# A change to a kernel

A Trainium2 kernel in raw Bass. Each change is traced through the code before it is run; then its result is given, and at the end why.

## The inputs

From the reference program:

~~~python
D_MODEL = 1024
BATCH = 1
SEQ = 512
DEPTH = 1
DEC_BATCH = 8
DEC_SEQ = 1
PAST_LEN = 2048
PAGE_SIZE = 128
HEAD_DIM = 64
N_HEADS = D_MODEL // HEAD_DIM
N_KV = 4
HPG = N_HEADS // N_KV
CMP_STRIDE = 16
CMP_BLOCK = 2 * CMP_STRIDE
CMP_HIDDEN = HEAD_DIM
SEL_BLOCK = 64
N_SELECT = 16
WINDOW = 512
Q_BLOCK = 128
S5_WIDTH = D_MODEL // 2
S5_CH = 16
S5_GROUPS = S5_WIDTH // S5_CH
S5_STATE = 64
D_FF = 4 * D_MODEL
D_Q = N_HEADS * HEAD_DIM
D_KV = N_KV * HEAD_DIM
D_IN = D_Q + 6 * D_KV + 3 * N_HEADS + S5_WIDTH + 2 * D_MODEL
SPLITS = [D_Q, D_Q + 6 * D_KV, D_Q + 6 * D_KV + 3 * N_HEADS, D_Q + 6 * D_KV + 3 * N_HEADS + S5_WIDTH]
EPS = 1e-6
NEG = -1e30
FORCE = 1e4
WIN_CACHE = min(WINDOW, PAST_LEN)
N_PAGES = PAST_LEN // PAGE_SIZE
N_PHYS = DEC_BATCH * N_PAGES + max(1, (DEC_BATCH * N_PAGES) // 4)
kernel_name = 'nsa_s5_gated_hybrid_step'
~~~

The reference program's inputs, by name, type and shape:

~~~text
x_prompt: float32 [1, 512, 1024]
x_sample: float32 [8, 1, 1024]
cache_kv_cmp: float32 [160, 128, 2, 4, 64]
cache_kv_slc: float32 [160, 128, 2, 4, 64]
state_kv_win: float32 [8, 512, 2, 4, 64]
state_s5: float32 [8, 32, 64, 2]
page_table: int32 [8, 16]
norm_mix_pre: float32 [1024]
norm_mix_post: float32 [1024]
norm_mlp_pre: float32 [1024]
norm_mlp_post: float32 [1024]
w_in: float32 [1024, 5168]
cmp_pe_k: float32 [32, 64]
cmp_w1_k: float32 [32, 64, 64]
cmp_w2_k: float32 [64, 64]
cmp_pe_v: float32 [32, 64]
cmp_w1_v: float32 [32, 64, 64]
cmp_w2_v: float32 [64, 64]
s5_a_re: float32 [32, 64]
s5_a_im: float32 [32, 64]
s5_log_dt: float32 [32]
s5_b_re: float32 [32, 64, 16]
s5_b_im: float32 [32, 64, 16]
s5_c_re: float32 [32, 16, 64]
s5_c_im: float32 [32, 16, 64]
s5_d: float32 [512]
s5_w_glu: float32 [512, 512]
s5_b_glu: float32 [512]
w_branch_nsa: float32 [1024, 1024]
w_branch_s5: float32 [512, 1024]
w_out: float32 [1024, 1024]
w_mlp_up: float32 [1024, 4096]
w_mlp_down: float32 [4096, 1024]
~~~

## The kernel

This version passes the check below. Parts that the changes do not touch are left out, as marked.

~~~python
from contextlib import ExitStack
import numpy as np
import concourse.bass as bass
from concourse import mybir
ALU = mybir.AluOpType
ACT = mybir.ActivationFunctionType
AX = mybir.AxisListType.X
F32 = mybir.dt.float32
BF16 = mybir.dt.bfloat16
I32 = mybir.dt.int32
P = 128
D = 1024
KD = D // P
T = 512
TT = T // P
NB = 8
NT = T + NB
HALF = NT // 2
PAGE = 128
N_PAGES = 16
N_PHYS = 160
NG, HPG, DH = 4, 4, 64
NH = NG * HPG
KVW = 2 * NG * DH
STRIDE = 16
NCH = N_PAGES * PAGE // STRIDE
NC = NCH - 1
NCP = T // STRIDE - 1
SELB = 64
NSEL = 33
TOPK = 16
WIN = 512
G5, N5, C5 = 32, 64, 16
NST = G5 // 2
FF = 4096
KF = FF // P
EPS = 1e-6
NEG = -1e30
FORCE = 1e4
C_KV = 1024
C_GN = C_KV + 3 * KVW
C_U = C_GN + 3 * NH
C_GM = C_U + 512
TWO_PI = 2.0 * np.pi
RND = 12582912.0
SLOT = 4096
NS = 3
CO_ID = 0
CO_MASK = CO_ID + P
CO_CMASK = CO_MASK + P
CO_ROWV = CO_CMASK + TT * NCP
CO_HSUM = CO_ROWV + TT
CO_HSUMT = CO_HSUM + 32
CO_BM = CO_HSUMT + P
CO_BMT = CO_BM + NB
CO_HM = CO_BMT + P
CO_ROW = CO_HM + NH
CO_GM16 = CO_ROW + 2
CO_PG = CO_GM16 + 4 * NB
CO_N = CO_PG + 4
# ... lines 61 to 78 left out
    j = np.arange(NSEL)
    tie = np.broadcast_to((j[None, :] < j[:, None]).astype(np.float32), (32, NSEL, NSEL)).copy()
    return c, tie
def stream_plan():
    plan = [("win", (C_U, 512), 1, 0)]
    plan += [("win", (C_KV + KVW * c, 512), 1, 0) for c in range(3)]
    plan += [("win", (C_GN, 3 * NH), 1, 0)]
    plan += [("q", (p,), 8, 0) for p in (1, 0)]
    plan += [("cmp", (NB, 0), 4, 0)]
    for b in range(NB):
        plan += [("cmp", (b, half), 0, 2) for half in range(2)]
    for q in range(4):
        plan += [("kpage", (q, bh), 8, 8) for bh in range(2)]
    plan += [("winrows", (0, bh), 4, 0) for bh in range(2)]
    for bh in range(2):
        plan += [("winrows", (1, bh), 4, 0)]
        plan += [("vpage", (q, bh), 16, 0) for q in range(4)]
    plan += [("glu", (), 1, 0)]
    plan += [("mix", (m,), 7, 0) for m in range(KD)]
    plan += [("out", (m,), 1, 0) for m in range(2)]
    plan += [("up", (m,), 1, 0) for m in range(KF // 4)]
    plan += [("down", (m,), 1, 0) for m in range(KD)]
    return plan
PLAN = stream_plan()
SLAB = {(k, a): n for n, (k, a, _, _) in enumerate(PLAN)}
def landed_counts(who):
    counts, total = [], [0] * NS
    for n, entry in enumerate(PLAN):
        total[n % NS] += 16 * entry[2 + who]
        counts.append(total[n % NS])
    return counts
LANDED = [landed_counts(0), landed_counts(1)]
def projection_units():
    u_tiles = [("gemm", ("win", (C_U, 512)), m, P, ("u", m)) for m in range(4)]
# ... lines 113 to 128 left out
HEAD_UNITS, REST_UNITS = projection_units()
N_UNITS_A = len(HEAD_UNITS) + len(REST_UNITS)
SLOT_AFTER = [i for i, unit in enumerate(REST_UNITS)
              if 5 <= i < 20 and i % 2 or unit == ("gemm", ("win", (C_GN, 3 * NH)), 0, 3 * NH, ("gn",))
              or unit[0] == "gemm" and unit[4][0] == "q"][:NST]
KV_TILES = [(c, m) for c in range(3) for m in range(4)]
def build(nc, a):
    with ExitStack() as ctx:
        def sb(name, shape, dt=F32):
            return ctx.enter_context(nc.sbuf_tensor(name, shape, dt))
        def sem(name):
            return ctx.enter_context(nc.semaphore(name))
# ... lines 141 to 144 left out
        hT = sb("hT", [P, KD, NT])
        QO = sb("QO", [P, 2 * KD * NT])
        KVU = sb("KVU", [P, 12 * NT])
        kvs = sb("kvs", [NB, 3 * KVW])
        R = sb("R", [P, 17920])
# ... lines 150 to 158 left out
        def tiny(n):
            used[0] += n
            assert used[0] <= 1696
            return small[:, used[0] - n:used[0]]
# ... lines 163 to 168 left out
        ssq, rstd = tiny(5), tiny(5)
        epsb = tiny(1)
        sqm = tiny(5 * KD).rearrange("p (t m) -> p t m", t=5)
# ... lines 172 to 184 left out
        PS = ctx.enter_context(nc.psum_tensor("PS", [P, 8, 512], F32))
# ... lines 186 to 201 left out
        yg_ready = sem("yg_ready")
        ssq_ready = sem("ssq_ready")
        root_ready = sem("root_ready")
        xn_ready = sem("xn_ready")
        xnt_full = sem("xnt_full")
        xnt_free = sem("xnt_free")
        pair_full = sem("pair_full")
        pair_free = sem("pair_free")
# ... lines 210 to 271 left out
        gain_in = sem("gain_in")
        x2_in = sem("x2_in")
        x1_ready = sem("x1_ready")
        f_ready = sem("f_ready")
        tie_in = sem("tie_in")
        od_ready = sem("od_ready")
        pcp_ready = sem("pcp_ready")
        vz_ready = sem("vz_ready")
# ... lines 280 to 288 left out
        BBT = R[:, 0:4096].rearrange("p (r i c) -> p r i c", r=2, i=NST)
        CCT = R[:, 4096:8192].rearrange("p (r i c) -> p r i c", r=2, i=NST)
        BBP = R[:, 8192:12288].rearrange("p (r i c) -> p r i c", r=2, i=NST)
        CCP = R[:, 12288:16384].rearrange("p (r i c) -> p r i c", r=2, i=NST)
        TAB = R[:, 8192:16384].rearrange("p (s r i t) -> p s r i t", s=2, r=2, i=4)
        WK = R[:, 16384:16896]
        STO = QO[0:9, KD * NT:KD * NT + 4096].rearrange("p (i c r) -> p i c r", i=NST, r=2)
# ... lines 296 to 301 left out
        BAS = KVU[:, 4 * NT:4 * NT + 2048].rearrange("p (r i t) -> p r i t", r=2, i=NST)
        BAK = R[:, 16896:17920].rearrange("p (r i t) -> p r i t", r=2, i=NST // 2)
# ... lines 304 to 308 left out
        XT = QO[:, KD * NT:KD * NT + 4096].rearrange("p (s c) -> p s c", s=8)
        w1c = R[:, 1536:3584].rearrange("p (k s h) -> p k s h", k=2, s=8)
        w2 = R[:, 3584:3648]
        SH = R[:, 3680:4192]
        PRE = R[:, 4192:4704]
        GEL = R[:, 4704:5216]
# ... lines 315 to 317 left out
        ROWST = R[:, 9824:9824 + 6144].rearrange("p (w c) -> p w c", w=3)
        QP = R[:, 9824:10336].rearrange("p (q b c) -> p q b c", q=2, b=NB)
        SA = R[:, 11872:13921]
        SW = R[:, 13921:14434]
        SC = R[:, 14434:14563]
        IMP = R[0:32, 14564:14697]
        SSEL = R[0:32, 14700:14733]
        SELX = R[:, 14740:14773]
        GH = R[:, 14780:14828]
        CMPA = R[0:32, 14828:15917].rearrange("p (j i) -> p j i", j=NSEL)
        CMPB = R[0:32, 1536:2625].rearrange("p (j i) -> p j i", j=NSEL)
        TIE = R[0:32, 2625:3714].rearrange("p (j i) -> p j i", j=NSEL)
        PTA = R[:, 1536:4096].rearrange("p (g c) -> p g c", c=P)
        PTN = R[0:NB, 4096:4352].rearrange("p (r c) -> p r c", r=2)
        PTC = R[:, 4352:4480]
        PNB = R[:, 4480:4496].rearrange("p (r b) -> p r b", r=2)
        OD = R[:, 4496:5008].rearrange("p (x d) -> p x d", d=DH)
        OS = R[:, 5008:5136].rearrange("p (b d) -> p b d", d=DH)
        KCZ = R[:, 16672:16796].rearrange("p (q j n) -> p q j n", q=2, j=2)
        PP = R[:, 9824:11872].rearrange("p (s r c) -> p s r c", s=2, r=2)
        PTP = R[:, 11872:13920].rearrange("p (s k c) -> p s k c", s=2, k=2)
        VZ = R[:, 0:1024].rearrange("p (g h d) -> p g h d", g=NG, h=HPG)
        PTPC = [R[:, c:c + 512].rearrange("p (g c) -> p g c", g=NG) for c in (14784, 15296, 15808, 1024)]
        PCF = R[:, 5216:5216 + TT * NH * 32].rearrange("p (t h n) -> p t h n", t=TT, h=NH)
        PCP = PCF[:, :, :, 0:NCP]
# ... lines 343 to 348 left out
        x1 = QO[:, 0:5 * D].rearrange("p (t d) -> p t d", d=D)
        xn2 = QO[:, 5 * D:7 * D].rearrange("p (s d) -> p s d", s=2)
        gain = QO[:, 7 * D:8 * D]
        sqj = KVU[:, 5 * D:5 * D + 5 * P].rearrange("p (t c) -> p t c", t=5)
        fT = R[:, 0:KF * NT].rearrange("p (k t) -> p k t", t=NT)
        def slab(n):
            return stream[:, n % NS, :]
        def slab_page(arg, x, keys):
            b = 2 * (x // 4) + arg[1] if keys else 4 * arg[1] + x // 4
            return b * N_PAGES + 4 * arg[0] + x % 4
        def wait_slab(eng, n):
            if PLAN[n][2]:
                eng.wait_ge(slab_in[n % NS], LANDED[0][n])
            if PLAN[n][3]:
                eng.wait_ge(rows_in[n % NS], LANDED[1][n])
        def pair(u):
            return PS[:, 2 * (u % 2):2 * (u % 2) + 2, :]
        def halves(ap):
            return ap.rearrange("p (h t) -> p h t", h=2)
        UA = N_UNITS_A
        U_GLU = UA
        U_MIX = U_GLU + 4
        U_OUT = U_MIX + 4 * KD
        U_UP = U_OUT + 2 * KD
        U_DOWN = U_UP + KF
        CB = [NB] + list(range(NB))
        CW = [(0, NB, 0, kind) for kind in range(2)]
        CW += [(1 + b, b, half, kind) for b in range(NB) for half in range(2) for kind in range(2)]
        KR = [(q, 2 * jj + bh, p) for q in range(5) for bh in range(2) for p in range(2) for jj in range(4)]
        TASKS = [(t, p, h, r, 2 if t < 2 else 1) for t in range(TT) for p in range(2)
                 for h in range(0, HPG, 2 if t < 2 else 1) for r in range(2)]
        NTK = len(TASKS)
        R_SE, R_IMP, R_SEL, R_SA = 9, 14, 30, 73
        R_CS = [34 + 10 * t for t in range(TT)]
        R_CE = [r + 5 for r in R_CS]
        PT_BANK = (5, 6, 7, 5, 6, 7, 5, 6, 7, 5)
        V_STEPS = [(kind, bh, q) for bh in range(2) for kind, q in
                   [("own", 0), ("win", 0)] + [("page", q) for q in range(4)]]
        V_AT = {1 + 4 * i: step for i, step in enumerate(V_STEPS)}
        def softmaxes(n):
            nx = TASKS[n][4]
            return [(nx * j + x, x, j, 256 * x) for x in range(nx) for j in range(2)]
        def score_block(n, j, c0):
            t = TASKS[n][0]
            return PS[:, 2 * (n % 2) + j, c0:c0 + P * (t + 1)]
        def scale_probs(eng, n, i, x, j, c0):
            t, p, h, r, nx = TASKS[n]
            col = 3 * ((2 * p + j) * HPG + h + x) + 1 + r
            k = 4 * (n % 2) + i
            S = PP[:, n % 2, j, c0:c0 + P * (t + 1)]
            return eng.tensor_scalar(S, S, ainv[:, k:k + 1], gtm[:, t, col:col + 1], ALU.mult, ALU.mult)
        def blocks(n, ap, w):
            if TASKS[n][4] == 1:
                return ap[:, 0:w].unsqueeze(1)
            return ap.rearrange("p (x c) -> p x c", x=2)[:, :, 0:w]
        def out_block(n):
            t, p, h, r, nx = TASKS[n]
            return oT[:, 4 * p + h:4 * p + h + nx, P * t:P * t + P]
        OUT_ORDER = [("g", 0)]
# ... lines 408 to 412 left out
        def _(sp):
            sp.dma_start(consts[:, :], a["consts"]).then_inc(consts_in, 16)
            def par(dst, src):
                sp.dma_start(dst, src, allow_slow_non_contiguous=True).then_inc(par_in, 16)
# ... lines 417 to 437 left out
            def compression_weights():
                sp.wait_ge(bu_full, NST)
                for k, kv in enumerate("kv"):
                    w1 = a[f"cmp_w1_{kv}"].rearrange("(f q s) (e i) h -> f q i (s e) h", f=2, q=4, e=2)
                    pe_ = a[f"cmp_pe_{kv}"].rearrange("(f q s) (e i) -> q i f (s e)", f=2, q=4, e=2)
                    for q in range(4):
                        for f in range(2):
                            col = 64 * (f ^ k)
                            sp.dma_start(w1c[32 * q:32 * q + 32, k, :, col:col + 64], w1[f, q]).then_inc(w1_in, 16)
                            sp.dma_start(peT[32 * q:32 * q + 32, k, f], pe_[q, :, f],
                                         allow_slow_non_contiguous=True).then_inc(w1_in, 16)
                    sp.dma_start(w2[64 * k:64 * k + 64, :], a[f"cmp_w2_{kv}"]).then_inc(w1_in, 16)
            for n, (kind, arg, count, _) in enumerate(PLAN):
# ... lines 451 to 456 left out
                S = slab(n)
# ... lines 458 to 494 left out
                elif kind == "mix":
                    c0 = arg[0] * P
                    dst = S[:, 0:3 * D].rearrange("p (w k c) -> p w k c", w=3, c=P)
                    for w in range(2):
                        sp.dma_start(dst[:, w], wq[:, :, C_GM + w * D + c0:C_GM + w * D + c0 + P]).then_inc(done, 16)
                    wn = a["w_branch_nsa"].rearrange("(q j h d) c -> q j d h c", q=2, j=2, h=HPG)
                    for q in range(2):
                        for j in range(2):
                            sp.dma_start(dst[64 * j:64 * j + 64, 2, 4 * q:4 * q + 4, :],
                                         wn[q, j][:, :, c0:c0 + P]).then_inc(done, 16)
                    sp.dma_start(S[:, 3 * D:3 * D + 512].rearrange("p (k c) -> p k c", c=P),
                                 a["w_branch_s5"].rearrange("(k p) c -> p k c", p=P)[:, :, c0:c0 + P]
                                 ).then_inc(done, 16)
                elif kind == "out":
                    sp.dma_start(S.rearrange("p (k c) -> p k c", c=512),
                                 a["w_out"].rearrange("(k p) c -> p k c", p=P)[:, :, 512 * arg[0]:512 * arg[0] + 512]
                                 ).then_inc(done, 16)
                elif kind == "up":
                    sp.dma_start(S.rearrange("p (k c) -> p k c", c=512),
                                 a["w_mlp_up"].rearrange("(k p) c -> p k c", p=P)[:, :, 512 * arg[0]:512 * arg[0] + 512]
                                 ).then_inc(done, 16)
                elif kind == "down":
                    sp.dma_start(S.rearrange("p (k c) -> p k c", c=P),
                                 a["w_mlp_down"].rearrange("(k p) c -> p k c", p=P)[:, :, P * arg[0]:P * arg[0] + P]
                                 ).then_inc(done, 16)
        ROWS = [P] * TT + [NB]
        N_PAR = 8
        NORM_UNITS = [(t, half) for t in range(5) for half in range(2)]
        @block.gpsimd
        def _(pool):
            n_ch = [0]
            def link(ins):
                n_ch[0] += 1
                ins.then_inc(pool_ch, 1)
                pool.wait_ge(pool_ch, n_ch[0])
            for r, name in enumerate(("s5_b_re", "s5_b_im")):
                for g in range(2):
                    pool.dma_start(bld[64 * g:64 * g + 64, r, :, :], a[name].rearrange("(i g) n c -> g n i c", g=2)[g],
                                   allow_slow_non_contiguous=True).then_inc(bld_in, 16)
            nc.gpsimd.memset(R[:, 8192:12288], 0.0).then_inc(zero_ready, 1)
            nc.gpsimd.memset(R[:, 12288:16384], 0.0).then_inc(zero_ready, 1)
            pool.wait_ge(unit_ready, 1)
            def extend(out_r, out_i, in_r, in_i, u_r, u_i, wk):
                nc.gpsimd.tensor_tensor(out_r, in_r, u_r, ALU.mult)
                link(nc.gpsimd.tensor_tensor(wk, in_i, u_i, ALU.mult))
                link(nc.gpsimd.tensor_tensor(out_r, out_r, wk, ALU.subtract))
                nc.gpsimd.tensor_tensor(out_i, in_r, u_i, ALU.mult)
                link(nc.gpsimd.tensor_tensor(wk, in_i, u_r, ALU.mult))
                link(nc.gpsimd.tensor_tensor(out_i, out_i, wk, ALU.add))
            def square(to, of):
                (vr, vi), (xr, xi) = to, of
                nc.gpsimd.tensor_tensor(tp0, xi, xi, ALU.mult)
                link(nc.gpsimd.tensor_tensor(tp1, xr, xi, ALU.mult))
                link(nc.gpsimd.tensor_tensor(vr, xr, xr, ALU.mult))
                nc.gpsimd.tensor_tensor(vr, vr, tp0, ALU.subtract)
                link(nc.gpsimd.tensor_tensor(vi, tp1, tp1, ALU.add))
# ... lines 551 to 585 left out
            for n, (kind, arg, _, count) in enumerate(PLAN):
# ... lines 587 to 597 left out
                for x in range(1, 16, 2):
                    at = slab_page(arg, x, kind == "kpage")
                    pool.indirect_dma_start(dst[:, x, :], None, slc_rows, bass.IndirectOffsetOnAxis(
                        ap=row_kv[:, at:at + 1], axis=0)).then_inc(rows_in[n % NS], 16)
            pool.wait_ge(xt_used, len(KR))
            link(nc.gpsimd.memset(VZ, 0.0))
            for hh in range(HPG):
                nc.gpsimd.tensor_copy(VZ[32 * hh:32 * hh + 32, :, hh, :],
                                      vc[0:32, NB, :].rearrange("p (g d) -> p g d", g=NG)).then_inc(vz_ready, 1)
                pool.wait_ge(vz_ready, hh + 1)
            for n in range(NTK):
                if n == 24:
                    pool.dma_start(a["kv_win_sample"][:, 0:WIN - 1].rearrange("b t k g d -> b (t k g d)"),
                                   a["state_kv_win"][:, 1:WIN].rearrange("b t k g d -> b (t k g d)")
                                   ).then_inc(copies, 16)
                pool.wait_ge(as_rec, n + 1)
                for i, x, j, c0 in softmaxes(n):
                    if j == 0:
                        ins = scale_probs(nc.gpsimd, n, i, x, j, c0)
                ins.then_inc(as_p, 1)
            pool.wait_ge(copies, 16)
        @block.scalar
        def _(act):
            n_ch = [0]
            def link(ins):
                n_ch[0] += 1
                ins.then_inc(act_ch, 1)
                act.wait_ge(act_ch, n_ch[0])
            def root(c0, c1, rows):
                return nc.scalar.activation(ssq[0:rows, c0:c1], ssq[0:rows, c0:c1], ACT.Sqrt, scale=1.0 / D,
                                            bias=epsb[0:rows, :])
            def rms(src, junk_, ready):
                for t, r in enumerate(ROWS):
                    ready(t)
                    link(nc.scalar.activation(junk_[0:r, :], src[0:r, t, :], ACT.Square,
                                              accum_out=ssq[0:r, t:t + 1]))
                    root(t, t + 1, r).then_inc(root_ready, 1)
            act.wait_ge(eps_ready, 1)
            rms(xtm, junk, lambda t: act.wait_ge(x_in[t], 16))
# ... lines 637 to 723 left out
            def xt_evac(r, w):
                act.wait_ge(xt_full, r + 1)
                if r >= 8:
                    act.wait_ge(xt_used, r - 7)
                bank = 6 + r % 2
                nc.scalar.activation(XT[:, r % 8, 0:w], PS[:, bank, 0:w], ACT.Copy).then_inc(xt_ready, 1)
            def gelu(k, b):
                w = 4 * (NC if b < NB else NCP)
                act.wait_ge(pre_ready, k + 1)
                if k:
                    act.wait_ge(l2_full, k)
                nc.scalar.activation(GEL[:, 0:w], PRE[:, 0:w], ACT.Gelu_apprx_tanh).then_inc(gelu_ready, 1)
# ... lines 736 to 817 left out
            def out_units(base, stage, which):
                for i, (kind, m) in enumerate(OUT_ORDER):
                    u = base + i
                    if kind == "g":
                        act.wait_ge(pair_full, u + 1)
                    pr = pair(u)
                    if kind == "g":
                        ins = nc.scalar.activation(halves(stage[:, m % 2, :]), pr[:, :, 0:HALF], ACT.Copy)
                    else:
                        act.wait_ge(yg_ready, KD * which + m + 1)
                        act.wait_ge(pair_free, u)
                        for t in range(TT):
                            nc.scalar.activation(sqj[:, t, :], pr[:, 0, P * t:P * t + P], ACT.Square,
                                                 accum_out=sqm[:, t, m:m + 1])
                        ins = nc.scalar.activation(sqj[0:NB, TT, :], pr[0:NB, 1, 0:P], ACT.Square,
                                                   accum_out=sqm[0:NB, TT, m:m + 1])
                    ins.then_inc(pair_free, 1)
                act.wait_ge(ssq_ready, which + 1)
                root(0, TT, P)
                root(TT, TT + 1, NB).then_inc(root_ready, 1)
            out_units(U_OUT, zo, 0)
            rms(x1, R[:, 0:D], lambda t: act.wait_ge(x1_ready, t + 1))
            act.dma_start(gain, a["norm_mlp_post"].rearrange("(o d) -> o d", o=1).to_broadcast([P, D])
                          ).then_inc(gain_in, 16)
            for m in range(KF):
                u = U_UP + m
                act.wait_ge(pair_full, u + 1)
                nc.scalar.activation(halves(fT[:, m, :]), pair(u)[:, :, 0:HALF], ACT.Relu).then_inc(pair_free, 1)
            out_units(U_DOWN, hT, 1)
            for t in range(5):
                act.wait_ge(x1_ready, 6 + t)
                if t < TT:
                    act.dma_start(a["y_prompt"][0, P * t:P * t + P, :], x1[:, t, :]).then_inc(stores, 16)
                else:
                    act.dma_start(a["y_sample"].rearrange("b o d -> (b o) d"), x1[0:NB, TT, :]).then_inc(stores, 16)
            act.wait_ge(stores, 16 * 8)
        @block.vector
        def _(dve):
            n_ch = [0]
            def link(ins):
                n_ch[0] += 1
                ins.then_inc(dve_ch, 1)
                dve.wait_ge(dve_ch, n_ch[0])
            V = nc.vector
            V.memset(epsb, EPS).then_inc(eps_ready, 1)
            dve.wait_ge(consts_in, 16)
            def pre_norm(first, src, dst, gains, roots, make=None):
                def evac(t):
                    for half in range(2):
                        v = first + 2 * t + half
                        w = ROWS[t]
                        dve.wait_ge(xnt_full, v + 1)
                        V.tensor_tensor(hT[:, 4 * half:4 * half + 4, P * t:P * t + w],
                                        PS[:, 4 + v % 4, 0:4 * w].rearrange("p (k c) -> p k c", k=4),
                                        gains[:, 4 * half:4 * half + 4].unsqueeze(2).to_broadcast([P, 4, w]),
                                        ALU.mult).then_inc(xnt_free, 1)
                if make:
                    make(0)
                for t, r in enumerate(ROWS):
                    if make and t + 1 < len(ROWS):
                        make(t + 1)
                    dve.wait_ge(root_ready, roots + t + 1)
                    link(V.reciprocal(rstd[0:r, t:t + 1], ssq[0:r, t:t + 1]))
                    if t >= 2:
                        dve.wait_ge(xnt_full, first + 2 * (t - 1))
                    V.tensor_scalar(dst[0:r, t % 2, :], src[0:r, t, :], rstd[0:r, t:t + 1], None,
                                    ALU.mult).then_inc(xn_ready, 1)
                    if t:
                        evac(t - 1)
                evac(4)
# ... lines 888 to 925 left out
            CR, CI = (x.unsqueeze(2).to_broadcast([P, NST, C5]) for x in (cor, coi))
# ... lines 927 to 939 left out
            def y_evac(q):
                dve.wait_ge(y_full, q + 1)
                V.scalar_tensor_tensor(uT[:, q, 0:T], uT[:, q, 0:T], s5d[:, q:q + 1], PS[:, 6, 0:T],
                                       ALU.mult, ALU.add)
                V.scalar_tensor_tensor(uT[:, q, T:NT], uT[:, q, T:NT], s5d[:, q:q + 1], PS[:, 7, 0:NB],
                                       ALU.mult, ALU.add).then_inc(y_free, 1)
# ... lines 946 to 948 left out
            AR, AI, NI = (x.unsqueeze(2).to_broadcast([P, NST, NB]) for x in (abr, abi, nabi))
# ... lines 950 to 1076 left out
            def selected(q):
                dve.wait_ge(s_full, q + 1)
                link(V.tensor_tensor(SA[:, 512 * q:512 * q + 512].rearrange("p (j t) -> p j t", t=SELB),
                                     PS[:, q, :].rearrange("p (j t) -> p j t", t=SELB),
                                     SELX[:, 8 * q:8 * q + 8].unsqueeze(2).to_broadcast([P, 8, SELB]), ALU.add))
                link(V.reduce_max(pmx[:, q:q + 1], SA[:, 512 * q:512 * q + 512 + (q == 3)], AX))
# ... lines 1083 to 1141 left out
            for n in range(NTK + 2):
                if n < NTK:
# ... lines 1144 to 1146 left out
                    S = PS[:, bank:bank + 2, :]
                    if nx == 2:
                        S = S.rearrange("p j (x c) -> p (j x) c", x=2)
                    D_ = S[:, :, P * t:P * t + P]
# ... lines 1151 to 1191 left out
            for m in range(KD):
                dve.wait_ge(pair_free, U_MIX + 4 * m + 4)
                A, B, N_, S_ = (mxb[:, m % 2, w, :] for w in range(4))
# ... lines 1195 to 1197 left out
            def post_norm(which, base, roots):
                dve.wait_ge(gain_in, 16 * (which + 1))
                for i, (kind, m) in enumerate(OUT_ORDER):
                    if kind == "t":
                        dve.wait_ge(pair_full, base + i + 1)
                        pr, c = pair(base + i), slice(P * m, P * m + P)
                        V.tensor_tensor(ytm[0:NB, TT, c], pr[0:NB, 1, 0:P], gain[0:NB, c], ALU.mult)
                        V.tensor_tensor(ytm[:, 0:TT, c], pr[:, 0, :].rearrange("p (t c) -> p t c", t=TT),
                                        gain[:, c].unsqueeze(1).to_broadcast([P, TT, P]),
                                        ALU.mult).then_inc(yg_ready, 1)
                dve.wait_ge(pair_free, base + len(OUT_ORDER))
                V.tensor_reduce(ssq[:, 0:TT], sqm[:, 0:TT, :], AX, ALU.add)
                V.tensor_reduce(ssq[0:NB, TT:5], sqm[0:NB, TT:5, :], AX, ALU.add).then_inc(ssq_ready, 1)
                dve.wait_ge(root_ready, roots + 1)
                V.reciprocal(rstd[:, 0:TT], ssq[:, 0:TT])
                link(V.reciprocal(rstd[0:NB, TT:5], ssq[0:NB, TT:5]))
                def add(t):
                    r = ROWS[t]
                    V.scalar_tensor_tensor(x1[0:r, t, :], ytm[0:r, t, :], rstd[0:r, t:t + 1], x1[0:r, t, :],
                                           ALU.mult, ALU.add).then_inc(x1_ready, 1)
                return add
            add = post_norm(0, U_OUT, 5)
            dve.wait_ge(x2_in, 32)
            pre_norm(10, x1, xn2, gT[:, 1, :], 6, add)
            for m in range(KF):
                dve.wait_ge(pair_free, U_UP + m + 1)
                V.tensor_tensor(fT[:, m, :], fT[:, m, :], fT[:, m, :], ALU.mult).then_inc(f_ready, 1)
            add = post_norm(1, U_DOWN, 11)
            for t in range(5):
                add(t)
        @block.tensor
        def _(pe):
            M = nc.tensor.matmul
            def tp(out, in_, rows=P):
                return nc.tensor.transpose(out, in_, ident[0:rows, 0:rows])
            def norm_transposes(first, src):
                for v0, (t, half) in enumerate(NORM_UNITS):
                    v = first + v0
                    r = ROWS[t]
                    pe.wait_ge(xn_ready, first // 2 + t + 1)
                    if v >= 4:
                        pe.wait_ge(xnt_free, v - 3)
                    for k in range(4):
                        ins = tp(PS[:, 4 + v % 4, r * k:r * k + r],
                                 src[0:r, t % 2, P * (4 * half + k):P * (4 * half + k) + P], r)
                    ins.then_inc(xnt_full, 1)
            def open_pair(u):
                if u >= 2:
                    pe.wait_ge(pair_free, u - 1)
            def gemm(u, lhs, rhs, w=P):
                n = len(lhs)
                for hf in range(2):
                    for k in range(n):
                        ins = M(pair(u)[0:w, hf, 0:HALF], lhs[k], rhs[k][:, HALF * hf:HALF * hf + HALF],
                                start=(k == 0), stop=(k == n - 1))
                return ins
            def back(u, src, w=P):
                for t in range(TT):
                    tp(pair(u)[:, 0, w * t:w * t + w], src[0:w, P * t:P * t + P], w)
                return tp(pair(u)[0:NB, 1, 0:w], src[0:w, T:NT], w)
# ... lines 1258 to 1264 left out
            def projection(u, unit):
# ... lines 1266 to 1268 left out
                if kind == "gemm":
# ... lines 1270 to 1273 left out
                    S = slab(n)[:, 0:KD * width].rearrange("p (k c) -> p k c", c=width)
# ... lines 1275 to 1383 left out
            def layer2(k):
                n = NC if CB[k] < NB else NCP
                pe.wait_ge(gelu_ready, k + 1)
                M(PS[0:64, 2 * (k % 2), 0:4 * n], w2[0:64, :], GEL[0:64, 0:4 * n], start=True, stop=True)
                for g in range(4):
                    ins = M(PS[0:n, 2 * (k % 2) + 1, 64 * g:64 * g + 64], GEL[64:128, n * g:n * g + n], w2[64:128, :],
                            start=True, stop=True)
                ins.then_inc(l2_full, 1)
# ... lines 1392 to 1408 left out
            def key_t(r):
# ... lines 1410 to 1414 left out
                S = slab(n).rearrange("p (b g c) -> p b g c", b=4, g=4)
# ... lines 1416 to 1423 left out
            def key_s(r0):
                pe.wait_ge(xt_ready, r0 + 4)
                if r0 == 64:
                    pe.wait_ge(sc_max, 1)
                for r in range(r0, r0 + 4):
                    q, b, p = KR[r]
                    jj, bh = b // 2, b % 2
                    M(PS[32 * jj:32 * jj + 32, q, :], QP[:, p, b, :], XT[:, r % 8, :],
                      start=(bh == 0 and p == 0), stop=(bh == 1 and p == 1)).then_inc(xt_used, 1)
                if r0 % 16 == 12:
                    pe.wait_ge(xt_used, r0 + 4)
                    pe.sem_inc(s_full, 1)
# ... lines 1436 to 1460 left out
            def scores(n):
                t, p, h, r, nx = TASKS[n]
                if n >= 2:
                    pe.wait_ge(as_exp, n - 1)
                for i, x, j, c0 in softmaxes(n):
                    ins = M(score_block(n, j, c0), qT[64 * j:64 * j + 64, 4 * p + h + x, P * t:P * t + P],
                            kT[64 * j:64 * j + 64, 2 * r + p, 0:P * (t + 1)], start=True, stop=True)
                ins.then_inc(as_full, 1)
# ... lines 1469 to 1520 left out
            def rows_of(b):
                return PS[32 * (b % 4):32 * (b % 4) + NH, 4, 256 * (b // 4):256 * (b // 4) + 256]
            def decode_values(kind, bh, q):
# ... lines 1524 to 1535 left out
                S = slab(n).rearrange("p (b g c) -> p b g c", b=4, g=4)
# ... lines 1537 to 1568 left out
            S = slab(n)[:, 0:2048].rearrange("p (k c) -> p k c", k=4)
# ... lines 1570 to 1579 left out
            for m in range(KD):
                n = SLAB[("mix", (m,))]
                wait_slab(pe, n)
                S = slab(n)[:, 0:3 * D].rearrange("p (w k c) -> p w k c", w=3, c=P)
# ... lines 1584 to 1598 left out
            def out_units(base, key, kt, per, src, stage):
                for i, (kind, m) in enumerate(OUT_ORDER):
                    u = base + i
                    open_pair(u)
                    if kind == "g":
                        n = SLAB[(key, (m // per,))]
                        wait_slab(pe, n)
                        S = slab(n).rearrange("p (k c) -> p k c", k=kt)
                        c = P * (m % per)
                        ins = gemm(u, [S[:, k, c:c + P] for k in range(kt)], [src[:, k, :] for k in range(kt)])
                        ins.then_inc(pair_full, 1)
                        if m % per == per - 1:
                            pe.wait_ge(pair_full, u + 1)
                            pe.sem_inc(slab_used, 1)
                    else:
                        back(u, stage[:, m % 2, :]).then_inc(pair_full, 1)
            pe.wait_ge(mix_ready, KD)
            out_units(U_OUT, "out", KD, 4, mT, zo)
            norm_transposes(10, xn2)
            pe.wait_ge(xnt_free, 20)
            for m in range(KF):
                u = U_UP + m
                open_pair(u)
                n = SLAB[("up", (m // 4,))]
                wait_slab(pe, n)
                S = slab(n).rearrange("p (k c) -> p k c", k=KD)
                c = P * (m % 4)
                ins = gemm(u, [S[:, k, c:c + P] for k in range(KD)], [hT[:, k, :] for k in range(KD)])
                ins.then_inc(pair_full, 1)
                if m % 4 == 3:
                    pe.wait_ge(pair_full, u + 1)
                    pe.sem_inc(slab_used, 1)
            pe.wait_ge(f_ready, KF)
            out_units(U_DOWN, "down", KF, 1, fT, hT)
INPUTS = ["x_prompt", "x_sample", "cache_kv_cmp", "cache_kv_slc", "state_kv_win", "state_s5", "page_table",
          "norm_mix_pre", "norm_mix_post", "norm_mlp_pre", "norm_mlp_post", "w_in",
          "cmp_pe_k", "cmp_w1_k", "cmp_w2_k", "cmp_pe_v", "cmp_w1_v", "cmp_w2_v",
          "s5_a_re", "s5_a_im", "s5_log_dt", "s5_b_re", "s5_b_im", "s5_c_re", "s5_c_im", "s5_d", "s5_w_glu",
          "s5_b_glu", "w_branch_nsa", "w_branch_s5", "w_out", "w_mlp_up", "w_mlp_down"]
KVS = (2, NG, DH)
OUTPUTS = [("y_prompt", (1, T, D)), ("y_sample", (NB, 1, D)),
# ... lines 1640 to 1643 left out
def kernel(**inputs):
# ... lines 1645 to 1651 left out
    for name, v in given.items():
        arrays[f"in_{name}"] = v
        aps[name] = nc.dram_tensor(f"in_{name}", v.shape, mybir.dt.from_np(v.dtype), kind="ExternalInput").ap()
    for name, shape in OUTPUTS:
        aps[name] = nc.dram_tensor(f"out_{name}", shape, F32, kind="ExternalOutput").ap()
# ... lines 1657 to 1660 left out
~~~

## The check

Each version is built for the chip and then run in the instruction-level simulator with its race detector on. The run must end, and the outputs must be finite and agree with the reference within bounds. A version can fail by a data race, a semaphore race, a deadlock, NaN or inf, wrong values, a read of memory that it has not written, or a refusal by the build. The simulator fills memory that was never written with NaN and refuses most reads of bytes that still belong to an earlier tile.

## Change 1, to the kernel above

~~~diff
--- before.py
+++ after.py
@@ -79,6 +79,8 @@
     j = np.arange(NSEL)
     tie = np.broadcast_to((j[None, :] < j[:, None]).astype(np.float32), (32, NSEL, NSEL)).copy()
     return c, tie
+MLP_SEQ = [("up", 0), ("up", 1), ("down", 0), ("up", 2), ("down", 1), ("up", 3), ("down", 2), ("down", 3)]
+MLP = [(kind, c, x) for kind, c in MLP_SEQ for x in range(4)]
 def stream_plan():
     plan = [("win", (C_U, 512), 1, 0)]
     plan += [("win", (C_KV + KVW * c, 512), 1, 0) for c in range(3)]
@@ -96,8 +98,7 @@
     plan += [("glu", (), 1, 0)]
     plan += [("mix", (m,), 7, 0) for m in range(KD)]
     plan += [("out", (m,), 1, 0) for m in range(2)]
-    plan += [("up", (m,), 1, 0) for m in range(KF // 4)]
-    plan += [("down", (m,), 1, 0) for m in range(KD)]
+    plan += [(kind, (c, h), 1, 0) for kind, c in MLP_SEQ for h in range(2)]
     return plan
 PLAN = stream_plan()
 SLAB = {(k, a): n for n, (k, a, _, _) in enumerate(PLAN)}
@@ -273,6 +274,16 @@
         x2_in = sem("x2_in")
         x1_ready = sem("x1_ready")
         f_ready = sem("f_ready")
+        th_ready = sem("th_ready")
+        tf_ready = sem("tf_ready")
+        ws_ready = sem("ws_ready")
+        pr_full = sem("pr_full")
+        pr_copied = sem("pr_copied")
+        pr_added = sem("pr_added")
+        mid_ready = sem("mid_ready")
+        sum_ready = sem("sum_ready")
+        yt_full = sem("yt_full")
+        yt_sq = sem("yt_sq")
         tie_in = sem("tie_in")
         od_ready = sem("od_ready")
         pcp_ready = sem("pcp_ready")
@@ -350,7 +361,38 @@
         xn2 = QO[:, 5 * D:7 * D].rearrange("p (s d) -> p s d", s=2)
         gain = QO[:, 7 * D:8 * D]
         sqj = KVU[:, 5 * D:5 * D + 5 * P].rearrange("p (t c) -> p t c", t=5)
-        fT = R[:, 0:KF * NT].rearrange("p (k t) -> p k t", t=NT)
+        F = R[:, 0:2 * KD * NT].rearrange("p (s k t) -> p s k t", s=2, k=KD)
+        TF = R[:, 8320:11440].rearrange("p (i k t) -> p i k t", i=3, k=4)
+        TH = R[:, 11440:14560].rearrange("p (i k t) -> p i k t", i=3, k=4)
+        WS = [x.rearrange("p (i k c) -> p i k c", i=4, k=4) for x in (R[:, 14560:16608], QO[:, 5 * D:7 * D])]
+        CX = [[R[:, c:c + HALF] for c in (16608, 16868, 17128, 17388)],
+              [KVU[:, c:c + HALF] for c in (4160, 4420, 4680, 5760)]]
+        yacc = KVU[:, 0:KD * NT].rearrange("p (k t) -> p k t", t=NT)
+        ytp = R[:, 0:TT * D].rearrange("p (t d) -> p t d", d=D)
+        yts = R[0:NB, 11440:11440 + D]
+        def mlp_blocks(w):
+            kind, c, x = MLP[w]
+            dst = F[:, c % 2] if kind == "up" else yacc
+            lo, hi = slice(0, HALF), slice(HALF, NT)
+            return dst[:, 2 * x, lo], dst[:, 2 * x, hi], dst[:, 2 * x + 1, lo], dst[:, 2 * x + 1, hi]
+        YT_AFTER = {29: (0, 1), 30: (2, 3), 31: (4, 5, 6, 7)}
+        BANK_USES = []
+        for w_ in range(len(MLP)):
+            BANK_USES += [("p", w_, i) for i in range(1, 8)]
+            BANK_USES += [(half, m, 0) for m in YT_AFTER.get(w_, ()) for half in "ts"]
+        BANK_AT = {use: i for i, use in enumerate(BANK_USES)}
+        def bank_of(*use):
+            return PS[:, BANK_AT[use] % 8, :]
+        def product_of(w, i):
+            return bank_of("p", w, i)[:, 0:HALF]
+        def mlp_weights(w):
+            kind, c, x = MLP[w]
+            n = SLAB[(kind, (c, x // 2))]
+            S = slab(n).rearrange("p (k c) -> p k c", k=KD)
+            c0 = 2 * P * (x % 2)
+            return n, S[:, 0:4, c0:c0 + P], S[:, 4:8, c0:c0 + P], S[:, 0:4, c0 + P:c0 + 2 * P], S[:, 4:8, c0 + P:c0 + 2 * P]
+        def adds_up(w):
+            return MLP[w][0] == "down" and MLP[w][1] > 0
         def slab(n):
             return stream[:, n % NS, :]
         def slab_page(arg, x, keys):
@@ -511,12 +553,12 @@
                                  ).then_inc(done, 16)
                 elif kind == "up":
                     sp.dma_start(S.rearrange("p (k c) -> p k c", c=512),
-                                 a["w_mlp_up"].rearrange("(k p) c -> p k c", p=P)[:, :, 512 * arg[0]:512 * arg[0] + 512]
-                                 ).then_inc(done, 16)
+                                 a["w_mlp_up"].rearrange("(k p) c -> p k c", p=P)
+                                 [:, :, D * arg[0] + 512 * arg[1]:D * arg[0] + 512 * arg[1] + 512]).then_inc(done, 16)
                 elif kind == "down":
-                    sp.dma_start(S.rearrange("p (k c) -> p k c", c=P),
-                                 a["w_mlp_down"].rearrange("(k p) c -> p k c", p=P)[:, :, P * arg[0]:P * arg[0] + P]
-                                 ).then_inc(done, 16)
+                    sp.dma_start(S.rearrange("p (k c) -> p k c", c=512),
+                                 a["w_mlp_down"].rearrange("(k p) c -> p k c", p=P)
+                                 [:, KD * arg[0]:KD * arg[0] + KD, 512 * arg[1]:512 * arg[1] + 512]).then_inc(done, 16)
         ROWS = [P] * TT + [NB]
         N_PAR = 8
         NORM_UNITS = [(t, half) for t in range(5) for half in range(2)]
@@ -616,6 +658,26 @@
                         ins = scale_probs(nc.gpsimd, n, i, x, j, c0)
                 ins.then_inc(as_p, 1)
             pool.wait_ge(copies, 16)
+            G = nc.gpsimd.tensor_tensor
+            for w in range(len(MLP)):
+                q1, p5, u2, u3 = CX[w % 2]
+                C11, C12, C21, C22 = mlp_blocks(w)
+                pool.wait_ge(pr_copied, 2 * w + 2)
+                if not adds_up(w):
+                    pool.wait_ge(pr_added, 5 * w + 1)
+                    G(C12, u2, p5, ALU.add).then_inc(mid_ready, 1)
+                    pool.wait_ge(pr_added, 5 * w + 3)
+                    G(C22, u3, p5, ALU.add).then_inc(sum_ready, 1)
+                    continue
+                pool.wait_ge(pr_added, 5 * w - 5)
+                G(C11, C11, q1, ALU.add)
+                G(C22, C22, p5, ALU.add)
+                pool.wait_ge(pr_added, 5 * w + 1)
+                link(G(C12, C12, p5, ALU.add))
+                G(C12, C12, u2, ALU.add).then_inc(mid_ready, 1)
+                pool.wait_ge(pr_added, 5 * w + 3)
+                G(C22, C22, u3, ALU.add)
+                G(C21, C21, u3, ALU.add).then_inc(sum_ready, 1)
         @block.scalar
         def _(act):
             n_ch = [0]
@@ -839,11 +901,24 @@
             rms(x1, R[:, 0:D], lambda t: act.wait_ge(x1_ready, t + 1))
             act.dma_start(gain, a["norm_mlp_post"].rearrange("(o d) -> o d", o=1).to_broadcast([P, D])
                           ).then_inc(gain_in, 16)
-            for m in range(KF):
-                u = U_UP + m
-                act.wait_ge(pair_full, u + 1)
-                nc.scalar.activation(halves(fT[:, m, :]), pair(u)[:, :, 0:HALF], ACT.Relu).then_inc(pair_free, 1)
-            out_units(U_DOWN, hT, 1)
+            for w in range(len(MLP)):
+                q1, p5 = CX[w % 2][0:2]
+                if w >= 2:
+                    act.wait_ge(pr_added, 5 * (w - 1))
+                    act.wait_ge(sum_ready, w - 1)
+                for i, to in ((1, q1), (2, p5)):
+                    act.wait_ge(pr_full, 7 * w + i)
+                    nc.scalar.activation(to, product_of(w, i), ACT.Copy).then_inc(pr_copied, 1)
+                for m in YT_AFTER.get(w, ()):
+                    act.wait_ge(yt_full, m + 1)
+                    for t in range(TT):
+                        nc.scalar.activation(sqj[:, t, :], bank_of("t", m, 0)[:, P * t:P * t + P], ACT.Square,
+                                             accum_out=sqm[:, t, m:m + 1])
+                    nc.scalar.activation(sqj[0:NB, TT, :], bank_of("s", m, 0)[0:NB, 0:P], ACT.Square,
+                                         accum_out=sqm[0:NB, TT, m:m + 1]).then_inc(yt_sq, 1)
+            act.wait_ge(ssq_ready, 2)
+            root(0, TT, P)
+            root(TT, TT + 1, NB).then_inc(root_ready, 1)
             for t in range(5):
                 act.wait_ge(x1_ready, 6 + t)
                 if t < TT:
@@ -1216,15 +1291,92 @@
                     V.scalar_tensor_tensor(x1[0:r, t, :], ytm[0:r, t, :], rstd[0:r, t:t + 1], x1[0:r, t, :],
                                            ALU.mult, ALU.add).then_inc(x1_ready, 1)
                 return add
+            def weight_sum(w, i):
+                n, A11, A12, A21, A22 = mlp_weights(w)
+                S1, S2, S3, S4 = (WS[w % 2][:, j] for j in range(4))
+                if i == 0:
+                    wait_slab(dve, n)
+                    if w >= 2:
+                        dve.wait_ge(pr_full, 7 * (w - 2) + 5)
+                    link(V.tensor_tensor(S1, A21, A22, ALU.add))
+                elif i == 1:
+                    link(V.tensor_tensor(S2, S1, A11, ALU.subtract))
+                elif i == 2:
+                    V.tensor_tensor(S3, A11, A21, ALU.subtract)
+                else:
+                    V.tensor_tensor(S4, A12, S2, ALU.subtract).then_inc(ws_ready, 1)
+            def token_sums(B, to):
+                B11, B12, B21, B22 = B[:, 0:4, 0:HALF], B[:, 0:4, HALF:NT], B[:, 4:8, 0:HALF], B[:, 4:8, HALF:NT]
+                link(V.tensor_tensor(to[:, 0], B12, B11, ALU.subtract))
+                link(V.tensor_tensor(to[:, 1], B22, to[:, 0], ALU.subtract))
+                V.tensor_tensor(B12, B22, B12, ALU.subtract)
+                return V.tensor_tensor(to[:, 2], B21, to[:, 1], ALU.subtract)
+            for i in range(4):
+                weight_sum(0, i)
             add = post_norm(0, U_OUT, 5)
             dve.wait_ge(x2_in, 32)
             pre_norm(10, x1, xn2, gT[:, 1, :], 6, add)
-            for m in range(KF):
-                dve.wait_ge(pair_free, U_UP + m + 1)
-                V.tensor_tensor(fT[:, m, :], fT[:, m, :], fT[:, m, :], ALU.mult).then_inc(f_ready, 1)
-            add = post_norm(1, U_DOWN, 11)
-            for t in range(5):
-                add(t)
+            dve.wait_ge(xnt_free, 20)
+            token_sums(hT, TH).then_inc(th_ready, 1)
+            def yt_gain(m):
+                dve.wait_ge(yt_full, m + 1)
+                c = slice(P * m, P * m + P)
+                V.tensor_tensor(yts[:, c], bank_of("s", m, 0)[0:NB, 0:P], gain[0:NB, c], ALU.mult)
+                V.tensor_tensor(ytp[:, :, c], bank_of("t", m, 0).rearrange("p (t c) -> p t c", t=TT),
+                                gain[:, c].unsqueeze(1).to_broadcast([P, TT, P]), ALU.mult).then_inc(yg_ready, 1)
+            for w, (kind, c, x) in enumerate(MLP):
+                q1, p5, u2, u3 = CX[w % 2]
+                C11, C12, C21, C22 = mlp_blocks(w)
+                more = w + 1 < len(MLP)
+                def add_product(i, to, other):
+                    dve.wait_ge(pr_full, 7 * w + i)
+                    V.tensor_tensor(to, product_of(w, i), other, ALU.add).then_inc(pr_added, 1)
+                if w >= 2:
+                    dve.wait_ge(sum_ready, w - 1)
+                dve.wait_ge(pr_copied, 2 * w + 1)
+                add_product(3, u2, q1)
+                if more:
+                    weight_sum(w + 1, 0)
+                    weight_sum(w + 1, 1)
+                dve.wait_ge(mid_ready, w + 1)
+                add_product(4, C12, C12)
+                dve.wait_ge(pr_added, 5 * w + 1)
+                add_product(5, u3, u2)
+                if more:
+                    weight_sum(w + 1, 2)
+                    weight_sum(w + 1, 3)
+                add_product(6, C11, C11 if adds_up(w) else q1)
+                if adds_up(w):
+                    dve.wait_ge(sum_ready, w + 1)
+                else:
+                    dve.wait_ge(pr_added, 5 * w + 3)
+                add_product(7, C21, C21 if adds_up(w) else u3)
+                dve.wait_ge(pr_added, 5 * w + 5)
+                dve.wait_ge(sum_ready, w + 1)
+                if kind == "up":
+                    f = F[:, c % 2, 2 * x:2 * x + 2, :]
+                    V.scalar_tensor_tensor(f, f, 0.0, f, ALU.max, ALU.mult).then_inc(f_ready, 1)
+                    dve.wait_ge(f_ready, 4 * c + x + 1)
+                if (kind, c, x) == ("up", 0, 3):
+                    token_sums(F[:, 0], TF).then_inc(tf_ready, 1)
+                if (kind, x) == ("down", 3) and c < 2:
+                    token_sums(F[:, (c + 1) % 2], TF).then_inc(tf_ready, 1)
+                if (kind, c, x) == ("up", 3, 3):
+                    token_sums(F[:, 1], TH).then_inc(tf_ready, 1)
+                if w == 29:
+                    dve.wait_ge(gain_in, 32)
+                for m in YT_AFTER.get(w, ()):
+                    yt_gain(m)
+            dve.wait_ge(yt_sq, KD)
+            V.tensor_reduce(ssq[:, 0:TT], sqm[:, 0:TT, :], AX, ALU.add)
+            V.tensor_reduce(ssq[0:NB, TT:5], sqm[0:NB, TT:5, :], AX, ALU.add).then_inc(ssq_ready, 1)
+            dve.wait_ge(root_ready, 12)
+            V.reciprocal(rstd[:, 0:TT], ssq[:, 0:TT])
+            link(V.reciprocal(rstd[0:NB, TT:5], ssq[0:NB, TT:5]))
+            for t, r in enumerate(ROWS):
+                y = ytp[:, t, :] if t < TT else yts
+                V.scalar_tensor_tensor(x1[0:r, t, :], y, rstd[0:r, t:t + 1], x1[0:r, t, :],
+                                       ALU.mult, ALU.add).then_inc(x1_ready, 1)
         @block.tensor
         def _(pe):
             M = nc.tensor.matmul
@@ -1616,20 +1768,61 @@
             out_units(U_OUT, "out", KD, 4, mT, zo)
             norm_transposes(10, xn2)
             pe.wait_ge(xnt_free, 20)
-            for m in range(KF):
-                u = U_UP + m
-                open_pair(u)
-                n = SLAB[("up", (m // 4,))]
+            pe.wait_ge(pair_free, U_OUT + 2 * KD)
+            def wait_bank(*use):
+                at = BANK_AT[use] - 8
+                if at < 0:
+                    return
+                what, w, i = BANK_USES[at]
+                if what == "p" and i <= 2:
+                    pe.wait_ge(pr_copied, 2 * w + i)
+                elif what == "p":
+                    pe.wait_ge(pr_added, 5 * w + i - 2)
+                else:
+                    pe.wait_ge(yt_sq, w + 1)
+                    pe.wait_ge(yg_ready, KD + w + 1)
+            def product(w, i, lhs, rhs):
+                wait_bank("p", w, i)
+                for k in range(4):
+                    ins = M(product_of(w, i), lhs[:, k, :], rhs[:, k, :], start=(k == 0), stop=(k == 3))
+                ins.then_inc(pr_full, 1)
+            def yt_back(m):
+                wait_bank("t", m, 0)
+                wait_bank("s", m, 0)
+                for t in range(TT):
+                    tp(bank_of("t", m, 0)[:, P * t:P * t + P], yacc[:, m, P * t:P * t + P])
+                tp(bank_of("s", m, 0)[0:NB, 0:P], yacc[:, m, T:NT]).then_inc(yt_full, 1)
+            for w, (kind, c, x) in enumerate(MLP):
+                n, A11, A12, A21, A22 = mlp_weights(w)
+                S1, S2, S3, S4 = (WS[w % 2][:, j] for j in range(4))
+                if kind == "up":
+                    B, TB = hT, TH
+                else:
+                    B, TB = F[:, c % 2], TH if c == 3 else TF
+                    if x == 0:
+                        pe.wait_ge(f_ready, 4 * c + 4)
                 wait_slab(pe, n)
-                S = slab(n).rearrange("p (k c) -> p k c", k=KD)
-                c = P * (m % 4)
-                ins = gemm(u, [S[:, k, c:c + P] for k in range(KD)], [hT[:, k, :] for k in range(KD)])
-                ins.then_inc(pair_full, 1)
-                if m % 4 == 3:
-                    pe.wait_ge(pair_full, u + 1)
+                product(w, 1, A11, B[:, 0:4, 0:HALF])
+                pe.wait_ge(ws_ready, w + 1)
+                if w == 0:
+                    pe.wait_ge(th_ready, 1)
+                if kind == "down" and x == 0:
+                    pe.wait_ge(tf_ready, c + 1)
+                product(w, 2, S1, TB[:, 0])
+                product(w, 3, S2, TB[:, 1])
+                product(w, 4, S4, B[:, 4:8, HALF:NT])
+                product(w, 5, S3, B[:, 0:4, HALF:NT])
+                product(w, 6, A12, B[:, 4:8, 0:HALF])
+                product(w, 7, A22, TB[:, 2])
+                if x % 2 == 1:
+                    pe.wait_ge(pr_full, 7 * w + 7)
                     pe.sem_inc(slab_used, 1)
-            pe.wait_ge(f_ready, KF)
-            out_units(U_DOWN, "down", KF, 1, fT, hT)
+                if w in YT_AFTER:
+                    for m in YT_AFTER[w]:
+                        if m % 2 == 0:
+                            pe.wait_ge(pr_added, 5 * (28 + m // 2) + 5)
+                            pe.wait_ge(sum_ready, 28 + m // 2 + 1)
+                        yt_back(m)
 INPUTS = ["x_prompt", "x_sample", "cache_kv_cmp", "cache_kv_slc", "state_kv_win", "state_s5", "page_table",
           "norm_mix_pre", "norm_mix_post", "norm_mlp_pre", "norm_mlp_post", "w_in",
           "cmp_pe_k", "cmp_w1_k", "cmp_w2_k", "cmp_pe_v", "cmp_w1_v", "cmp_w2_v",
~~~

### Trace

1. The diff, in order.
 - `MLP_SEQ`, `MLP`, `PLAN`: 16 MLP slabs in a new order, keys `(kind,(c,h))`, one DMA each.
 - New semaphores: `th_ready`, `tf_ready`, `ws_ready`, `pr_full`, `pr_copied`, `pr_added`, `mid_ready`, `sum_ready`, `yt_full`, `yt_sq`.
 - `fT` goes. New views: `F` R[0:8320], `TF` R[8320:11440], `TH` R[11440:14560], `WS`, `CX`, `yacc` KVU[0:4160], `ytp` R[0:4096], `yts` R[0:8, 11440:12464]. `BANK_USES` rotates all 8 PSUM banks.
 - SP loads: "down" slabs become 8 k-tiles by 512 columns.
 - Pool: SBUF adds per product group.
 - ACT: copies products 1 and 2, then squares the transposed outputs.
 - DVE: weight sums, token sums, five product adds, relu-square, `yt_gain`, final norm.
 - PE: seven products per unit, `yt_back`.

2. Units: `MLP` has 32 entries: up0 w0-3, up1 4-7, down0 8-11, up2 12-15, down1 16-19, up3 20-23, down2 24-27, down3 28-31. Slabs still number 16, and PE increments `slab_used` at odd x, 16 times. DVE reads of a slab end before `ws_ready` w+1, on which PE waits before product 2, so `slab_used` covers them. The slab side closes.

3. Algebra: S1=A21+A22, S2=S1-A11, S3=A11-A21, S4=A12-S2; T1=B12-B11, T2=B22-T1, B12 becomes B22-B12, third sum is B21-T2. Products are A11·B11, S1·T1, S2·T2, S4·B22, S3·(B22-B12), A12·B21, A22·(B21-T2). C11=p1+p6, u2=p1+p3, u3=u2+p5, C12=u2+p2+p4, C22=u3+p2, C21=u3+p7. This is Winograd's form with the sign of the last product absorbed. Values are right if operands stay intact.

4. Bank rotation. First eight uses: (0,1..7),(1,1) on banks 0..7. Before them PE waits `pair_free` U_OUT+16 and `xnt_free` 20, so the older readers are gone. Use 8, product 2 of w=1, takes bank 0 and waits `pr_copied` 1, as ("p",0,1) requires. Product 3 of w=1 waits `pr_copied` 2; product 4 waits `pr_added` 1, the add of product 3. The counts 2w+i and 5w+i-2 agree with ACT's and DVE's order. A transposed bank is reused after `yt_sq` m+1 and `yg_ready` 8+m+1. PE overwrites close.

5. Sums and counters. w=0: ACT copies q1, p5 (`pr_copied` 2); DVE u2 gives `pr_added` 1; Pool C12 gives `mid_ready` 1; DVE adds p4 (2), u3 (3), C11 (4), C21 (5); Pool C22 gives `sum_ready` 1. Then relu-square waits 5 and 1. For w=16, Pool waits `pr_added` 75, the end of w=15, and DVE's C11 add follows `mid_ready` 17, which comes after Pool's C11 instruction. CX reuse: ACT at w waits `pr_added` 5(w-1) and `sum_ready` w-1, the end of w-2. This closes. All Pool operands are in SBUF, and DVE adds take one PSUM tensor, both legal.

6. Weight sums: `weight_sum(w+1,0)` waits `pr_full` 7(w-1)+5, the last S product of the unit that used that buffer. `WS[1]` lies over `xn2`, read by the transposes, which `xnt_free` 20 finishes. `WS[0]` is written before `post_norm(0)` at R[14560:16608]; the place of `zo`, `mT` and `mxb` is in left-out lines, so this stays open without guess.

7. Token sums: `tf_ready` 1 after w=3, 2 after w=11, 3 after w=19, 4 after w=23; PE waits c+1 at down c. TF rewritten at w=11 follows `pr_full` 7·11+7, so PE's reads in down0 are done. At w=23 `token_sums(F[:, 1], TH)` puts the sums for down3 into TH, and PE takes `TH if c == 3 else TF`. So TH is live through w=31.

8. Is `yts` free of TH? `yts = R[0:NB, 11440:11440 + D]` while TH starts at 11440 with each index 4·260=1040 columns. So `yts` occupies columns 0..1023 of TH[:,0] on partitions 0..7, and TH[:,0] is T1 of down3, read by `product(w, 2, S1, TB[:, 0])` at w=28..31.
 DVE at w=29 runs `yt_gain(0)`, which waits `yt_full` 1 and writes `yts[:, 0:128]`. PE makes `yt_full` 1 after w=29's products, does `yt_back(1)`, then goes to w=30. Its waits there are the slab, the banks and `ws_ready` 31, which DVE raised earlier in its own w=29 before `yt_gain`. Bank waits of product (30,1) and (30,2): before them come uses ("p",29,1..7), then t0, s0, t1, s1, so (30,1) sits 8 after ("p",29,4) and (30,2) 8 after ("p",29,5). They wait `pr_added` 147 and 148, both before `yt_gain`. So nothing orders PE's read of TH[0:8,0,0,:] in product (30,2) against DVE's write of those bytes.

9. Are the values hurt too? Product (31,2) waits `ws_ready` 32, raised at DVE w=30, after `yt_gain(0)` and `yt_gain(1)`. It reads T1 with partitions 0..7 overwritten in columns 0..255 on every schedule, so the last output block would also be wrong. The unordered pair comes earlier in time.

10. Who reads the transposed bank? ACT at w=29 waits only `yt_full` m+1, then squares `bank_of("t", m, 0)`. DVE waits the same `yt_full` m+1, then multiplies out of the same bank. The removed `out_units` had ACT wait `yg_ready` for DVE's read first; the new loop has no such wait. The Trainium skill's PSUM page says ScalarE and VectorE reads of one bank and quadrant at once collide, reads against reads included. This is a second unordered pair, a PSUM bank conflict.

11. Remaining: `ytp` lies over F[0], last read by down2 (w=27), whose `pr_full` DVE has met before w=29. `yacc` and `CX[1]` are written after `post_norm(0)` has read `ytm`, since product 2 of w=0 waits `th_ready`. `gain` is awaited at 32. Deadlock: PE's `yt_back(0)` waits `pr_added` 145 and `sum_ready` 29, both from w=28; at w=31 m=6 waits 160 and 32, which DVE and Pool reach before `yt_gain(4)`. No cycle appears.

12. Weighing: two orderings are missing in the tail, DVE's `yts` write against PE's read of TH at w=30, and ACT with DVE on the same transposed bank from m=0. Both are data races and come before the certain wrong values of w=31 reach an output. The forecast is a data race, with wrong values as the fallback if the detector were silent.

Verdict before the run: it fails with a data race (chance of passing: 4 in 100).

### Result

The version failed with a data race.

~~~text
RaceCondition: Single-core race (core 0)
WRITE(R) without proper synchronization with prior op READ(R) which is PE instruction #4113, but this WRITE is only synchronized with PE instructions through #4103.
Prior Instruction I-13500 :  PE Matmult wait:S[pr_added]>=148 out=[dt.float32@PS_set+3584:[[4096, 128], [1, 260]]] in=[dt.float32@R_set+11440:[[17920, 128], [1, 260]], dt.float32@R_set+14560:[[17920, 128], [1, 128]]] start_tensor_calc=True stop_tensor_calc=False tile_size=(128, 128) tile_position=(0, 0) 
Current Instruction I-8079 : DVE TensorTensor wait:S[yt_full]>=1 out=[dt.float32@R_set+11440:[[17920, 8], [1, 128]]] in=[dt.float32@PS_set+1536:[[4096, 8], [1, 128]], dt.float32@QO_set+7168:[[8320, 8], [1, 128]]] op=AluOpType.mult 
~~~

## Trying a fix

Steps 8 and 10. The message is step 8's pair: PE #4113 (`pr_added` 148) reads `TH[:, 0]` at 11440, DVE I-8079 writes `yts` there, synchronized only through #4103. `TF` at 8320 is dead after w=27. Step 10's missing `yg_ready` wait, which the message does not name, is restored too.

~~~diff
--- before.py
+++ after.py
@@ -370,5 +370,5 @@
         yacc = KVU[:, 0:KD * NT].rearrange("p (k t) -> p k t", t=NT)
         ytp = R[:, 0:TT * D].rearrange("p (t d) -> p t d", d=D)
-        yts = R[0:NB, 11440:11440 + D]
+        yts = R[0:NB, 8320:8320 + D]
         def mlp_blocks(w):
             kind, c, x = MLP[w]
@@ -912,4 +912,5 @@
                 for m in YT_AFTER.get(w, ()):
                     act.wait_ge(yt_full, m + 1)
+                    act.wait_ge(yg_ready, KD + m + 1)
                     for t in range(TT):
                         nc.scalar.activation(sqj[:, t, :], bank_of("t", m, 0)[:, P * t:P * t + P], ACT.Square,
~~~

`yts` now occupies columns 8320 to 9343, clear of `F`, `ytp` and `TH`; DVE has met the `pr_full` counts of w=28 before writing it, so the down2 reads of `TF` are over. The ACT wait follows `yt_gain` of the same m, which needs only `yt_full`, so no cycle appears; `yt_sq` 8 then also covers the DVE writes read by the final norm. The remaining risk is a fault hidden in the unrun tail, or a numeric bound. Chance of passing: 87 in 100.

The patched version failed with a data race.

~~~text
RaceCondition: Single-core race (core 0)
WRITE(KVU) without proper synchronization with prior op WRITE(KVU) which is Activation instruction #607, but this WRITE is only synchronized with Activation instructions through #606.
Prior Instruction I-5540 : ACT Activation wait:S[yg_ready]>=9 out=[dt.float32@KVU_set+5120:[[6240, 128], [1, 128]], dt.float32@small_set+475:[[1696, 128], [1, 1]]] in=[dt.float32@PS_set+1024:[[4096, 128], [1, 128]], 0, 1, 0] func=ActivationFunctionType.Square 
Current Instruction I-5547 : ACT Activation wait:S[yg_ready]>=10 out=[dt.float32@KVU_set+5120:[[6240, 128], [1, 128]], dt.float32@small_set+476:[[1696, 128], [1, 1]]] in=[dt.float32@PS_set+2048:[[4096, 128], [1, 128]], 0, 1, 0] func=ActivationFunctionType.Square 
~~~

### A second try, on top of the first

The `yts` race is gone, and the run now reaches a fault it hid. Both parties are ACT squares writing `sqj` at KVU column 5120: I-5540 (`yg_ready` 9, m=0, `sqm` column 475) is Activation #607, and I-5547 (`yg_ready` 10, m=1, column 476) is synchronized only through #606. Every m reuses the same five `sqj` slices. The removed `out_units` waited `pair_free` u, which counted ACT's own previous squares; the change's `YT_AFTER` loop waits only on PE, and the first try added only DVE. ACT raises `yt_sq` once per m, on its last square, but never waits on it. The repair has ACT wait `yt_sq` m before the squares of m above 0, which orders all five slices for every later m without more scratch columns.

~~~diff
--- before.py
+++ after.py
@@ -913,4 +913,6 @@
                     act.wait_ge(yt_full, m + 1)
                     act.wait_ge(yg_ready, KD + m + 1)
+                    if m:
+                        act.wait_ge(yt_sq, m)
                     for t in range(TT):
                         nc.scalar.activation(sqj[:, t, :], bank_of("t", m, 0)[:, P * t:P * t + P], ACT.Square,
~~~

Before the squares of m, `yt_sq` has been raised m times by ACT's earlier squares, so the wait is always met and every `sqj` slice is ordered. No new count or buffer enters, and no cycle, since ACT waits only on instructions it has already issued. What remains is an unrun part of the tail: the final reduction, `x1` update and stores, whose waits mirror the passing kernel, and the numeric bounds. Chance of passing: 88 in 100.

The patched version passed the check.

The last run confirms both orderings on this simulator; the patched version was not run on a chip. The patch cures the reported races. The `yg_ready` hunk was never tested alone, and no run reported the bank conflict it addresses. It makes the kept `yt_full` wait redundant. "The removed `out_units`" is false: only the call `out_units(U_DOWN, hT, 1)` went. "needs only `yt_full`" omits `gain_in` 32.

## Why change 1 failed

The deciding rule comes from the message and the code: a write must be ordered after earlier reads of the same bytes. Before the change there were no token sums that an output buffer could lie over.

A chip would be harmed. `ws_ready` 32 is raised after `yt_gain(0)` and `yt_gain(1)`, so by the code product (31,2) reads overwritten sums on every schedule (not run).

The second message adds the rule for two writes of the same bytes by ScalarE: the detector asks for a wait or an explicit drain between them even though one engine makes both. Before the change, ACT's `pair_free` wait supplied it. The printed lines never read `sqj`; the needed results go to separate columns of `sqm`. So no wrong value on a chip follows from this second pair by the printed lines. On that reading the added `yt_sq` wait only satisfies the detector, while the move of `yts` removes a fault that a chip would meet.

The trace in hindsight. The forecast was right, by the real cause. Step 8 decided it.

Step 5 is false in one count, without effect on the verdict. It calls `pr_added` 75 the end of w=15, but unit w ends at 5w+5, so 75 is the end of w=14 and w=15 ends at 80. The wait is still enough there, since the `yacc` blocks that w=16 adds to were last written in w=8.

The trace missed the second race that the runs showed, between ACT's squares of m=0 and m=1 in `sqj`. Step 10 looked at the same loop and noted only the missing `yg_ready` wait. Its words "The removed `out_units`" are loose too: the function stays for `U_OUT`. Step 12 is wrong to call ACT with DVE on the transposed bank a data race: both only read it, so it is a bank conflict, as step 10 says. The forecast stands on the `yts` pair alone.

Step 10's bank conflict was not reported by either failing run. The patched version does not have it: `act.wait_ge(yg_ready, KD + m + 1)` puts ACT after DVE's read.

Step 6 left `WS[0]` against `zo`, `mT` and `mxb` open because their places are in left-out lines. Step 11's remark on `ytm` also rests on a place that is left out. The passing run meets no objection to either. Step 9's wrong values never came to be checked.

To carry over. When a change lays a new output buffer over an operand buffer, find the operand's last reader in the whole loop, including a conditional such as `TH if c == 3 else TF`, and check that the first overwrite waits for it. Where two engines read the same quadrant of one PSUM bank after the same semaphore, check that something orders one after the other. When a loop is rewritten, look for the wait that also ordered an engine's own reuse of a scratch buffer.
